# A change to a kernel

A Trainium2 kernel in Tile for eight cores. Each change is traced through the code before it is run; then its result is given, and at the end why.

## The inputs

From the reference program:

~~~python
D_MODEL = 1024
BATCH = 1
SEQ = 512
DEPTH = 2
N_MIXERS = 2
N_SSD_LAYERS = (DEPTH + 1) // 2
N_DSA_LAYERS = DEPTH // 2
EPS = 1e-6
SSD_EXPAND = 2
SSD_D_INNER = SSD_EXPAND * D_MODEL
SSD_HEAD_DIM = 64
SSD_HEADS = SSD_D_INNER // SSD_HEAD_DIM
SSD_GROUPS = 8
SSD_HEADS_PER_GROUP = SSD_HEADS // SSD_GROUPS
SSD_STATE = 128
SSD_CONV = 4
SSD_CHUNK = 128
SSD_GN = SSD_GROUPS * SSD_STATE
SSD_CONV_DIM = SSD_D_INNER + 2 * SSD_GN
SSD_PROJ = SSD_D_INNER + SSD_CONV_DIM + SSD_HEADS
ATT_HEADS = 16
ATT_KV_HEADS = 4
ATT_Q_PER_KV = ATT_HEADS // ATT_KV_HEADS
ATT_HEAD_DIM = 64
IDX_HEADS = 8
IDX_HEAD_DIM = 64
TOPK_MAX = 256
Q_BLOCK = 128
DSA_Q_END = ATT_HEADS * ATT_HEAD_DIM
DSA_K_END = DSA_Q_END + ATT_KV_HEADS * ATT_HEAD_DIM
DSA_V_END = DSA_K_END + ATT_KV_HEADS * ATT_HEAD_DIM
DSA_QI_END = DSA_V_END + IDX_HEADS * IDX_HEAD_DIM
DSA_KI_END = DSA_QI_END + IDX_HEAD_DIM
DSA_PROJ = DSA_KI_END + IDX_HEADS
MOE_GROUPS = 4
MOE_EXPERTS_PER_GROUP = 4
MOE_TOPK = 2
~~~

The reference program's inputs, by name, type and shape, before any split over the cores:

~~~text
x: bfloat16 [1, 512, 1024]
c: bfloat16 [1, 1024]
ada_w: bfloat16 [2, 1024, 6144]
ada_b: bfloat16 [2, 6144]
norm_mix: bfloat16 [2, 1024]
norm_ffn: bfloat16 [2, 1024]
ssd_w_in: bfloat16 [1, 1024, 6176]
ssd_conv_w: bfloat16 [1, 4, 4096]
ssd_conv_b: bfloat16 [1, 4096]
ssd_dt_bias: bfloat16 [1, 32]
ssd_a_log: bfloat16 [1, 32]
ssd_d: bfloat16 [1, 32]
ssd_norm: bfloat16 [1, 2048]
ssd_w_out: bfloat16 [1, 2048, 1024]
dsa_w_in: bfloat16 [1, 1024, 2120]
dsa_q_norm: bfloat16 [1, 64]
dsa_k_norm: bfloat16 [1, 64]
dsa_w_out: bfloat16 [1, 1024, 1024]
moe_w_group: bfloat16 [2, 1024, 4]
moe_b_group: bfloat16 [2, 4]
moe_w_expert: bfloat16 [2, 1024, 16]
moe_b_expert: bfloat16 [2, 16]
moe_w1: bfloat16 [2, 16, 1024, 256]
moe_w3: bfloat16 [2, 16, 1024, 256]
moe_w2: bfloat16 [2, 16, 256, 1024]
~~~

## The kernel

This version passes the check below. Parts that the changes do not touch are left out, as marked.

~~~python
import concourse.bass as bass
from concourse import mybir
from concourse.masks import make_identity
F32 = mybir.dt.float32
BF = mybir.dt.bfloat16
F16 = mybir.dt.float16
FR = mybir.dt.float32r
I32 = mybir.dt.int32
AF = mybir.ActivationFunctionType
ALU = mybir.AluOpType
AX = mybir.AxisListType
ET = mybir.EngineType
G8 = [list(range(8))]
# ... lines 14 to 21 left out
        "moe_w3": (None, e8, None, None),
        "moe_w2": (None, e8, None, None),
    }
def kernel(tc, ins, outs):
    nc = tc.nc
# ... lines 27 to 34 stand in the diff
    def gather(dst, src, pat):
        with tc.collective(replica_groups=G8, shared_outs=[d for d in dst], sems=1) as cc:
            tot = 0
            for d, s, p in zip(dst, src, pat):
                tot += bc(cc, d, s, p, 0)
            cc.wait_inc(cc.sems[0], tot, acquire=[d for d in dst])
    from contextlib import ExitStack
    with ExitStack() as es:
        cst = es.enter_context(tc.sbuf_pool(name="cst", bufs=1))
        ps = es.enter_context(tc.psum_pool(name="ps", bufs=8))
        def bank(shape, dt=F32):
            return ps.tile(shape, dt, name="bank", tag="bank")
        identf = cst.tile([128, 128], F32, name="identf")
        identb = cst.tile([128, 128], BF, name="identb")
        make_identity(nc, identb[:])
        io = cst.tile([128, 624], I32, name="io")
        GP.iota(io[:], pattern=[[1, 624]], base=-112, channel_multiplier=0)
        pc = cst.tile([128, 1], I32, name="pc")
        GP.iota(pc[:], pattern=[[0, 1]], base=0, channel_multiplier=1)
        make_identity(nc, identf[:])
        epsc = cst.tile([128, 1], F32, name="epsc")
        V.memset(epsc[:], EPS)
        ones = cst.tile([128, 128], F32, name="ones")
        V.memset(ones[:], 1.0)
        blk = cst.tile([128, 128], F32, name="blk")
# ... lines 60 to 62 left out
        onek = cst.tile([1, 128], BF, name="onek")
        V.memset(onek[:], 1.0)
        oner = cst.tile([1, 64], BF, name="oner")
        V.memset(oner[:], 1.0)
        sel = cst.tile([4, 512], F32, name="sel")
        GP.memset(sel[:], 1.0)
        GP.affine_select(out=sel[:], in_=sel[:], pattern=[[1, 512]], compare_op=ALU.is_ge, fill=0.0, base=0, channel_multiplier=-128)
        GP.affine_select(out=sel[:], in_=sel[:], pattern=[[-1, 512]], compare_op=ALU.is_ge, fill=0.0, base=127, channel_multiplier=128)
        ntri = cst.tile([128, 4, 128], BF, name="ntri")
        GP.memset(ntri[:], 0.0)
        GP.affine_select(out=ntri[:], in_=ntri[:], pattern=[[0, 4], [1, 128]], compare_op=ALU.is_ge, fill=NEG, base=0, channel_multiplier=-1)
        dsel = cst.tile([128, 128], F32, name="dsel")
        V.tensor_add(dsel[:, 0:64], identf[:, 0:64], identf[:, 64:128])
        V.tensor_copy(dsel[:, 64:128], dsel[:, 0:64])
        maskb = cst.tile([128, 512], F32, name="maskb")
        x0T = cst.tile([128, 8, 64], F32, name="x0T")
        x1T = cst.tile([128, 8, 64], F32, name="x1T")
        modA = [cst.tile([128, 8, 6], F32, name=f"modA{i}") for i in range(2)]
        vT = cst.tile([128, 52], F32, name="vT")
        aM = [cst.tile([128, 8], F32, name=f"aM{i}") for i in range(4)]
# ... lines 83 to 88 stand in the diff
        w2 = wp.tile([128, 2, 2, 1024], BF, name="w2")
        def load_moe(i, eng):
            for e in range(2):
                eng.dma_start(out=w1[:, e], in_=ins["moe_w1"][i, e].rearrange("(k p) f -> p k f", p=128))
                eng.dma_start(out=w3[:, e], in_=ins["moe_w3"][i, e].rearrange("(k p) f -> p k f", p=128))
            for e in range(2):
                eng.dma_start(out=w2[:, e], in_=ins["moe_w2"][i, e].rearrange("(f p) d -> p f d", p=128))
        def mod(i, j):
            return modA[i][:].rearrange("p r j -> p (r j)")[:, 8 * j:8 * j + 8]
        def rsqrt(y, v, n):
            S.activation(y, v, AF.Sqrt, bias=epsc[0:y.shape[0], :], scale=1.0 / n)
            V.reciprocal(y, y)
        pAg = tc.sbuf_pool(name="pA", bufs=1)
        pA = pAg.__enter__()
        t = lambda shape, dt, name, **k: pA.tile(shape, dt, name=name, **k)
# ... lines 104 to 110 stand in the diff
            SY.dma_start(out=x_sb[:, 2 * h:2 * h + 2], in_=xv[:, 2 * h:2 * h + 2])
        adaw = [cst.tile([128, 8, 768], BF, name=f"adaw{i}", tag="adaw") for i in range(2)]
        S.dma_start(out=vrow[40:52, :], in_=ins["ada_b"].rearrange("i (j p) -> (i j) p", p=128))
        S.dma_start(out=vrow[8:24, :], in_=ins["norm_mix"].rearrange("i (k p) -> (i k) p", p=128))
        S.dma_start(out=vrow[24:40, :], in_=ins["norm_ffn"].rearrange("i (k p) -> (i k) p", p=128))
# ... lines 116 to 121 left out
        def load_bc(h):
            k = slice(4 * h, 4 * h + 4)
            SY.dma_start(out=wib[:, k, 512:640], in_=win[:, k, bass.ds(pid * 128 + 4096, 128)])
            SY.dma_start(out=wib[:, k, 640:768], in_=win[:, k, bass.ds(pid * 128 + 5120, 128)])
        SY.dma_start(out=wib[:, :, 768:772], in_=win[:, :, bass.ds(pid * 4 + 6144, 4)])
# ... lines 127 to 129 left out
        def load_conv():
            cw, cbs = ins["ssd_conv_w"][0], ins["ssd_conv_b"]
            SY.dma_start(out=crow[0:4, :], in_=cw[:, bass.ds(pid * 256, 128)])
            SY.dma_start(out=crow[4:8, :], in_=cw[:, bass.ds(pid * 256 + 128, 128)])
            SY.dma_start(out=crow[8:12, :], in_=cw[:, bass.ds(pid * 128 + 2048, 128)])
            SY.dma_start(out=crow[12:16, :], in_=cw[:, bass.ds(pid * 128 + 3072, 128)])
            SY.dma_start(out=crow[16:18, :], in_=cbs[0, bass.ds(pid * 256, 256)].rearrange("(b p) -> b p", p=128))
            SY.dma_start(out=crow[18:19, :], in_=cbs[0:1, bass.ds(pid * 128 + 2048, 128)])
            SY.dma_start(out=crow[19:20, :], in_=cbs[0:1, bass.ds(pid * 128 + 3072, 128)])
            SY.dma_start(out=nrow[:], in_=ins["ssd_norm"][0:1, bass.ds(pid * 256, 256)])
        load_conv()
        h4 = t([4, 3], BF, "h4")
        for q, nm in enumerate(["ssd_dt_bias", "ssd_a_log", "ssd_d"]):
            SY.dma_start(out=h4[:, q:q + 1], in_=ins[nm][0, bass.ds(pid * 4, 4)].rearrange("(t c) -> t c", c=1))
        mloc = [cst.tile([128, 6], F32, name=f"mloc{i}") for i in range(2)]
        wi = cst.tile([128, 8, 772], FR, name="wi", tag="wi")
        xo = t([64, 1024], BF, "xo")
        def load_rest():
# ... lines 148 to 152 left out
            SY.dma_start(out=wib[:, :, 256:512], in_=win[:, :, bass.ds(pid * 256 + 2048, 256)])
            SY.dma_start(out=wib[:, :, 0:256], in_=win[:, :, bass.ds(pid * 256, 256)])
# ... lines 155 to 166 left out
        def warm(n, l, r):
            p = bank([128, 512])
            for _ in range(n):
                mm(p[0:l.shape[1], 0:r.shape[1]], l, r, True, True)
        msg = tc.manual_schedule(engines={ET.PE, ET.DVE, ET.Activation, ET.Pool, ET.SP})
# ... lines 172 to 221 left out
        def ada_fin(i):
            V.scalar_tensor_tensor(aM[2 * i][:], mod(i, 1), 1.0, vT[:, 8 + 8 * i:16 + 8 * i], ALU.add, ALU.mult)
            V.scalar_tensor_tensor(aM[2 * i + 1][:], mod(i, 4), 1.0, vT[:, 24 + 8 * i:32 + 8 * i], ALU.add, ALU.mult)
# ... lines 225 to 233 left out
        rb = t([128, 512], F32, "rb", tag="BT")
# ... lines 235 to 237 left out
        hh = cst.tile([128, 8, 512], FR, name="hh", tag="hh")
# ... lines 239 to 247 left out
        GP.tensor_copy(wi[:, :, 768:772], wib[:, :, 768:772])
        GP.tensor_copy(wi[:, 0:4, 512:640], wib[:, 0:4, 512:640])
        GP.tensor_copy(wi[:, 0:4, 640:768], wib[:, 0:4, 640:768])
        load_rest()
        wout = t([128, 16, 1024], BF, "wout", tag="wout")
        warm(6, identb[:], x_sb[:, 3, 0:512])
        xmul(0)
        ada_fin(0)
# ... lines 256 to 263 left out
        V.tensor_scalar(dd4[:], identf[0:4, 0:4], h4f[:, 2:3], None, ALU.mult)
# ... lines 265 to 267 left out
        S.activation(nA[:], h4f[:, 1:2], AF.Exp)
# ... lines 269 to 271 left out
        S.activation(dum[0:4, :], h4f[:, 0:1], AF.Softplus)
        hmul(7)
        GP.tensor_copy(wi[:, 4:8, 512:640], wib[:, 4:8, 512:640])
        GP.tensor_copy(wi[:, 4:8, 640:768], wib[:, 4:8, 640:768])
        GP.tensor_copy(wi[:, :, 256:512], wib[:, :, 256:512])
        GP.tensor_copy(wi[:, :, 0:256], wib[:, :, 0:256])
# ... lines 278 to 282 left out
        def projs(cols, hook=None):
            out = [bank([128, 512]) for _ in cols]
            for k in range(8):
                for p, (c0, w) in zip(out, cols):
                    mm(p[0:w, :], wi[:, k, c0:c0 + w], hh[:, k, :], k == 0, k == 7)
                if hook and k == 3:
                    hook()
            return out
        def small():
# ... lines 292 to 297 stand in the diff
        for tt in (2, 3):
            for j in range(4):
                V.tensor_scalar(dgc[:, 4 * tt + j, :], identf[:], cT[:, 4 * tt + j:4 * tt + j + 1], None, ALU.mult)
        (px0,) = projs([(256, 128)])
        (px1,) = projs([(384, 128)])
        dtT = t([4, 512], F32, "dtT")
        S.activation(dtT[:], pdt[0:4, :], AF.Softplus, bias=h4f[:, 0:1])
        def conv(tt, u):
            p = bank([128, 512])
            for j in range(4):
                mm(p[:], dgc[:, 4 * tt + j, :], u[:, j:j + 512], j == 0, j == 3)
            return p
        S.copy(us[2][:, 3:515], pB_[:])
        S.copy(us[3][:, 3:515], pC_[:])
        S.copy(us[0][:, 3:515], px0[:])
        dA = t([4, 512], F32, "dA")
        V.tensor_scalar(dA[:], dtT[:], nA[:, 0:1], -1.0, ALU.mult, ALU.mult)
        Acs = t([4, 512], F32, "Acs")
        for c in range(4):
            V.tensor_tensor_scan(Acs[:, 128 * c:128 * c + 128], ones[0:4, :], dA[:, 128 * c:128 * c + 128], 0.0, ALU.mult, ALU.add)
        Re = t([4, 4, 4], F32, "Re")
        V.tensor_mul(Re[:], identf[0:4, 0:4].unsqueeze(1).to_broadcast([4, 4, 4]), Acs[:, 127:512:128].unsqueeze(2).to_broadcast([4, 4, 4]))
        V.tensor_copy(Ahl[0:4, :], Acs[:])
        for tt in (0, 1):
            for j in range(4):
                V.tensor_scalar(dgc[:, 4 * tt + j, :], identf[:], cT[:, 4 * tt + j:4 * tt + j + 1], None, ALU.mult)
# ... lines 324 to 328 left out
        V.tensor_copy(pf[:, 0:1], pc[:])
        V.tensor_scalar(pf[:, 1:2], pf[:, 0:1], 64.0, -64.0, ALU.is_ge, ALU.mult)
        V.tensor_add(pf[:, 0:1], pf[:, 0:1], pf[:, 1:2])
        V.tensor_copy(pf[:, 2:3], pf[:, 0:1])
        for m in range(1, 4):
            V.tensor_scalar(pf[:, 1:2], pf[:, 0:1], 16.0 * m, 112.0, ALU.is_ge, ALU.mult)
            V.tensor_add(pf[:, 2:3], pf[:, 2:3], pf[:, 1:2])
        V.tensor_scalar(iof[:, 0:624], iof[:, 0:624], pf[:, 2:3], NEG, ALU.is_gt, ALU.mult)
        V.tensor_copy(maskb[:], iof[:, bass.ds(112 - pid * 16, 512)])
        BT = t([128, 512], F32, "BT", tag="BT")
# ... lines 339 to 370 left out
        cb = bank([128, 4, 128])
# ... lines 372 to 392 left out
        for cp in range(2):
            r = slice(2 * cp, 2 * cp + 2)
            V.tensor_mul(Xd[:, r], xp[cp][:], cols[:, r, :].unsqueeze(3).to_broadcast([128, 2, 4, 64]))
            for c in (2 * cp, 2 * cp + 1):
                if c < 3:
                    GP.tensor_mul(Xe[:, c], Xd[:, c], decE[:, c, :].unsqueeze(2).to_broadcast([128, 4, 64]))
# ... lines 399 to 401 left out
        for cp in range(2):
            r = slice(2 * cp, 2 * cp + 2)
            V.tensor_mul(XD[:, r], xp[cp][:], dskip[:].unsqueeze(1).unsqueeze(3).to_broadcast([128, 2, 4, 64]))
# ... lines 405 to 408 left out
        prev = t([128, 4, 4, 64], F32, "prev", tag="prev")
# ... lines 410 to 413 left out
        def states(c):
            sp = bank([128, 256])
            mm(sp[:], Bt[:, c, :], Xe[:, c].rearrange("p j d -> p (j d)"), True, True)
            spv[c] = sp[:].rearrange("p (j d) -> p j d", j=4)
        def carry(c):
            if c == 0:
                V.tensor_copy(prev[:, 1], spv[0])
            else:
                GP.tensor_mul(prev[:, c + 1], prev[:, c], chd[:, c, :].unsqueeze(2).to_broadcast([128, 4, 64]))
                V.tensor_add(prev[:, c + 1], prev[:, c + 1], spv[c])
        def ydiag(c):
            yb[c] = bank([128, 2, 256])
            for j in range(4):
                mm(yb[c][:, 0, 64 * j:64 * j + 64], Dm[:, c, j, :], Xd[:, c, j, :], True, True)
        def yoff(c):
            mm(yb[c][:, 1, :], CT[:, 128 * c:128 * c + 128], prev[:, c].rearrange("p j d -> p (j d)"), True, True)
        def yscale(c):
            o = XD[:, 4 + c]
            for j in range(4):
# ... lines 433 to 439 stand in the diff
            S.activation(XD[:, 4].rearrange("p j d -> p (j d)"), y2[:, c], AF.Square, accum_out=ss[:, c:c + 1])
            S.activation(rs[:, c:c + 1], ss[:, c:c + 1], AF.Sqrt, bias=epsc[:], scale=1.0 / 256)
        def yB(c):
            V.reciprocal(rs[:, c:c + 1], rs[:, c:c + 1])
            V.scalar_tensor_tensor(y2[:, c], y2[:, c], rs[:, c:c + 1], nwb[:], ALU.mult, ALU.mult)
            if c % 2 == 0:
                yTb[c // 2] = bank([128, 2, 2, 128])
            for q in range(2):
                PE.transpose(yTb[c // 2][:, c % 2, q, :], y2[:, c, 128 * q:128 * q + 128], identf[:])
        def yC(c):
            yq = yTb[c // 2][:, c % 2].rearrange("p q (s a) -> p s q a", s=8)
            a = slice(16 * (c % 2), 16 * (c % 2) + 16)
            S.copy(ysend[:, c // 2, :, :, 0, a], yq)
            V.tensor_sub(ysend[:, c // 2, :, :, 1, a], yq, ysend[:, c // 2, :, :, 0, a])
        szt = t([128, 4, 256], F32, "szt")
        def zproj(cp):
            p = bank([128, 2, 256])
            for cc_ in range(2):
                c = 2 * cp + cc_
                for k in range(8):
                    mm(p[:, cc_, :], hh[:, k, 128 * c:128 * c + 128], wi[:, k, 0:256], k == 0, k == 7)
            S.activation(szt[:, 2 * cp:2 * cp + 2, :], p[:], AF.Silu)
# ... lines 462 to 465 left out
        S.activation(dum[:], szt[:, 3, 0:1], AF.Sqrt, scale=0.0)
# ... lines 467 to 489 left out
        warm(6, identb[:], wout[:, 0, 0:512])
# ... lines 491 to 495 left out
        warm(14, identb[:], wout[:, 0, 0:512])
        yrecv = t([128, 2, 8, 2, 2, 32], BF, "yrecv", tag="Xe")
        with tc.collective(replica_groups=G8, shared_outs=[yrecv[:, f] for f in range(2)], sems=2) as cc:
            inc = [bc(cc, yrecv[:, f].rearrange("p r t h i -> p r (t h i)"), ysend[:, f].rearrange("p s t h i -> p s (t h i)"), ("rearrange", "R p S f -> S p R f"), f) for f in range(2)]
            for f in range(2):
# ... lines 501 to 507 stand in the diff
        def load_q(q):
            SY.dma_start(out=wq[:, :, 512 * q:512 * q + 512], in_=wdin[:, :, 512 * q:512 * q + 512])
        gate(wix[0:1, 0, 0:2], yrecv[0:1, 1, 0, 0, 0, 0:2])
        SY.dma_start(out=wix[:], in_=wdin[:, :, 1536:2120])
        load_q(2)
# ... lines 513 to 577 stand in the diff
                    mm(rp[:], hl[:, q, k, :], wr[i][:, k, :], k == 0 and q == 0, False)
            mm(rp[:], oner[:], br[i][:], False, True)
            lg = t2([64, 20], F32, "lg")
            V.tensor_copy(lg[:], rp[:])
            sm = t2([64, 40], F32, "sm")
            gm, ng, gs, w21, mxs = sm[:, 0:1], sm[:, 1:2], sm[:, 2:3], sm[:, 3:4], sm[:, 8:16]
            V.tensor_reduce(gm, lg[:, 0:4], axis=AX.X, op=ALU.max)
            V.tensor_scalar(ng, gm, -1.0, None, ALU.mult)
            S.activation(sm[:, 16:20], lg[:, 0:4], AF.Exp, bias=ng, accum_out=gs)
            oh = sm[:, 20:24]
# ... lines 588 to 694 stand in the diff
                for q in range(2):
                    mm(wip[64 * b:64 * b + 64, :], hl[:, q, k, :], wix[:, k, 576:584].rearrange("p (a b c) -> p b c a", a=2, b=2)[:, b], k == 0 and q == 0, k == 7 and q == 1)
        wcol = t2([128, 4], F32, "wcol")
        V.tensor_copy(wcol[:], wip[:])
        wt = t2([128, 4, 128], F32, "wt")
        for q4 in range(4):
            V.tensor_scalar(wt[:, q4, :], dsel[:], wcol[:, q4:q4 + 1], None, ALU.mult)
        kiv = kiall[:].rearrange("p r (c a) -> p c r a", c=4)
        scp = bank([128, 512])
        rls = []
        for q4 in range(4):
            b, pr = q4 // 2, q4 % 2
            rp = bank([128, 512])
            mm(rp[:], qi[64 * b:64 * b + 64, 2 * pr:2 * pr + 2, :].rearrange("p u t -> p (u t)"), kiv[64 * b:64 * b + 64], True, True)
            rl = t2([128, 512], F32, "rl", tag="s", bufs=4)
            if q4 % 2:
                V.tensor_scalar(rl[:], rp[:], 0.0, None, ALU.max)
            else:
                S.activation(rl[:], rp[:], AF.Relu)
# ... lines 714 to 719 stand in the diff
        vp = bank([64, 256])
        for k in range(8):
            for q in range(2):
                mm(vp[:], hl[:, q, k, :], wq[:, k, 1280:1536], k == 0 and q == 0, k == 7 and q == 1)
        qsq = t2([128, 10, 64], F32, "qsq")
        kr = t2([128, 2, 64], F32, "kr")
        S.activation(qsq[:, 8:10, :], kp[:], AF.Square)
        kss = bank([128, 2, 64])
        mm(kss[:], blk[:], qsq[:, 8:10, :], True, True)
        vs = t2([64, 256], BF, "vs")
        S.copy(vs[:], vp[:])
        rsqrt(kr[:], kss[:], 64)
        kpk16 = t2([128, 2, 2, 64], F16, "kpk16")
        for b in range(2):
            h = slice(64 * b, 64 * b + 64)
# ... lines 735 to 742 stand in the diff
            pj(qp[:, u, :], lambda k: wq[:, k, 128 * u:128 * u + 128])
        S.activation(qsq[:, 0:8, :], qp[:], AF.Square)
        qh = t2([128, 8, 64], F16, "qh")
        S.activation(qh[:], qp[:], AF.Copy, scale=qn[:, 0:1])
        qss = bank([128, 8])
        for kv in range(4):
            mm(qss[:, 2 * kv:2 * kv + 2], qsq[:, 2 * kv:2 * kv + 2, :].rearrange("p u t -> p (u t)"), blk[:, 0:128:64], True, True)
        rq = t2([128, 3, 8], F32, "rq")
        scf = t2([128, 512], F32, "scf")
        V.tensor_add(scf[:], scp[:], maskb[:])
        tk = t2([128, 256], F32, "tk")
        V.tensor_copy(tk[0:64, :], scf[0:64, 0:256])
        V.tensor_copy(tk[64:128, :], scf[64:128, 256:512])
        rsqrt(rq[:, 0], qss[:], 64)
        sall = t2([128, 8, 512], F32, "sall", tag="sall")
        k16 = kall[:]
        for kv in range(4):
            kv16 = k16[:, :, 64 * kv:64 * kv + 64].rearrange("p r (c a) -> p c r a", c=4)
            for b in range(2):
                sp = bank([128, 512])
                mm(sp[:], qh[64 * b:64 * b + 64, 2 * kv:2 * kv + 2, :].rearrange("p u t -> p (u t)"), kv16[64 * b:64 * b + 64], True, True)
                S.activation(sall[:, 2 * kv + b, :], sp[:], AF.Copy, scale=rq[:, 0, 2 * kv + b:2 * kv + b + 1])
        for w in (w1, w3):
            gate(w[0:1, :, 0, 0], kall[0:1, 0, 0:2])
        gate(w2[0:1, :, 0, 0], kall[0:1, 0, 0:2])
# ... lines 768 to 774 left out
        V.tensor_copy(Lx[0:64, :], L[64:128, :])
        V.tensor_copy(Lx[64:128, :], L[0:64, :])
        mn = t2([128, 128], F32, "mn")
        V.tensor_tensor(mn[:, 0:127], L[:, 0:127], Lx[:, 0:127][:, ::-1], ALU.min)
        V.tensor_tensor(mn[:, 127:128], L[:, 127:128], Lx[:, 127:128], ALU.max)
        thr = t2([128, 1], F32, "thr")
        V.tensor_reduce(thr[:], mn[:], axis=AX.X, op=ALU.max)
        mb = t2([128, 512], F32, "mb")
        V.tensor_scalar(mb[:], scf[:], thr[:, 0:1], NEG, ALU.is_lt, ALU.mult)
        V.tensor_add(mb[:], mb[:], maskb[:])
        st = t2([128, 3, 8], F32, "st")
        ov = bank([128, 8, 64])
        for n in range(8):
            V.tensor_tensor_reduce(sall[:, n, :], sall[:, n, :], mb[:], -0.125, 3e38, ALU.add, ALU.min, st[:, 0, n:n + 1])
            pb = t2([128, 512], BF, "pb", bufs=3)
            S.activation(pb[:], sall[:, n, :], AF.Exp, bias=st[:, 0, n:n + 1], scale=-1.0, accum_out=st[:, 1, n:n + 1])
            tp = bank([128, 4, 128], BF)
            for c in range(4):
                PE.transpose(tp[:, c, :], pb[:, 128 * c:128 * c + 128], identb[:])
            pt = t2([128, 4, 128], BF, "pt", bufs=3)
            (S.copy if n % 2 else V.tensor_copy)(pt[:], tp[:])
            for c in range(4):
                mm(ov[:, n, :], pt[:, c, :], vall[:, c, 64 * (n // 2):64 * (n // 2) + 64], c == 0, c == 3)
        V.reciprocal(st[:, 2, :], st[:, 1, :])
        on = t2([128, 8, 64], BF, "on")
        V.tensor_mul(on[:], ov[:], st[:, 2, :].unsqueeze(2).to_broadcast([128, 8, 64]))
        tp = bank([128, 4, 128], BF)
        for kv in range(4):
# ... lines 803 to 833 stand in the diff
        ow = out[0].rearrange("(c R a) d -> c a R d", c=4, R=8)
        for c in range(4):
            SY.dma_start(out=ow[c], in_=oall[16 * c:16 * c + 16])
~~~

## The check

Each version is built for the chip and then run in the instruction-level simulator with its race detector on. The run must end, and the outputs must be finite and agree with the reference within bounds. A version can fail by a data race, a semaphore race, a deadlock, NaN or inf, wrong values, a read of memory that it has not written, or a refusal by the build. The simulator fills memory that was never written with NaN and refuses most reads of bytes that still belong to an earlier tile. Tile gives a tile its slot at its first write; tiles of one tag take their slots in the order in which the code first writes them, while other ready work may be reordered; a deadlock over slots is found when the kernel is built.

## Change 1, to the kernel above

~~~diff
--- before.py
+++ after.py
@@ -27,8 +27,8 @@
     V, S, PE, GP, SY = nc.vector, nc.scalar, nc.tensor, nc.gpsimd, nc.sync
     out = outs[0]
     pid = nc.partition_id()
-    def mm(o, l, r, start, stop):
-        PE.matmul(o, l, r, start=start, stop=stop)
+    def mm(o, l, r, start, stop, **kw):
+        PE.matmul(o, l, r, start=start, stop=stop, **kw)
     def bc(cc, d, s, p, q):
         kind, p = p
         return cc.remote_dma_broadcast_einops(d, s, remote_sem=cc.sems[q], sizes={"a": 16} if "(c a)" in p else None, **{kind: p})
@@ -83,6 +83,14 @@
         wr = [cst.tile([128, 8, 20], BF, name=f"wr{i}") for i in range(2)]
         br = [cst.tile([1, 20], BF, name=f"br{i}") for i in range(2)]
         qn = cst.tile([128, 2], F32, name="qn")
+        hsq = cst.tile([128, 8, 64], F32, name="hsq")
+        xa = cst.tile([128, 8, 64], F32, name="xa")
+        aS = cst.tile([128, 8, 64], F32, name="aS")
+        sr = cst.tile([128, 4, 64], F32, name="sr")
+        hx = cst.tile([128, 8, 64], F16, name="hx")
+        shb = [cst.tile([128, 8, 2], BF, name=f"shb{n}") for n in range(3)]
+        selc = cst.tile([2, 256], FR, name="selc")
+        dum = cst.tile([128, 1], F32, name="dum")
         wp = es.enter_context(tc.sbuf_pool(name="wp", bufs=1))
         w1 = wp.tile([128, 2, 8, 256], BF, name="w1")
         w3 = wp.tile([128, 2, 8, 256], BF, name="w3")
@@ -104,7 +112,6 @@
         vrow = t([52, 128], BF, "vrow")
         x_sb = t([128, 4, 1024], BF, "x_sb", tag="xsb")
         xv = ins["x"][0].rearrange("(c p) d -> p c d", p=128)
-        dum = cst.tile([128, 1], F32, name="dum")
         S.activation(dum[:], epsc[:], AF.Silu)
         S.dma_start(out=vrow[0:8, :], in_=ins["c"][0].rearrange("(k p) -> k p", p=128))
         for h in range(2):
@@ -292,6 +299,10 @@
             PE.transpose(tpc[:, 0:20], crow[:], identb[0:20, 0:20])
             mm(dk[:, 256:512], onek[:], nrow[:], True, True)
         pdt, pB_, pC_ = projs([(768, 4), (512, 128), (640, 128)], small)
+        V.tensor_scalar(sr[:, 0].rearrange("p (c a) -> p c a", c=4), rb[:].rearrange("p (c t) -> p c t", c=4)[:, :, bass.ds(pid * 16, 16)], 1.0, None, ALU.min)
+        V.reciprocal(sr[:, 1], sr[:, 0])
+        V.tensor_copy(selc[:], sel[0:2, 0:256])
+        GP.tensor_mul(aS[:], aM[1][:].unsqueeze(2).to_broadcast([128, 8, 64]), sr[:, 0].unsqueeze(1).to_broadcast([128, 8, 64]))
         cT = t([128, 20], F32, "cT")
         V.tensor_copy(cT[:], tpc[:, 0:20])
         dgc = t([128, 16, 128], FR, "dgc", tag="xsb")
@@ -433,7 +444,7 @@
                 S.activation(o[:, j, :], yb[c][:, 1, 64 * j:64 * j + 64], AF.Copy, scale=eA[:, c, j:j + 1])
             GP.tensor_add(XD[:, c], XD[:, c], o)
         yTb = [None] * 2
-        ysend = t([128, 2, 8, 2, 2, 32], BF, "ysend")
+        ysend = t([128, 2, 8, 2, 2, 32], BF, "ysend", tag="prev")
         def yA(c):
             V.tensor_add(y2[:, c], yb[c][:, 0, :], xdf[:, c])
             V.tensor_mul(y2[:, c], y2[:, c], szt[:, c])
@@ -501,7 +512,6 @@
                 cc.wait_inc(cc.sems[f], inc[f], acquire=[yrecv[:, f]])
         wq = cst.tile([128, 8, 1536], BF, name="wq", tag="wi")
         wix = cst.tile([128, 8, 584], BF, name="wix", tag="adaw")
-        wo = cst.tile([128, 8, 1024], BF, name="wo", tag="hh")
         wdin = ins["dsa_w_in"][0].rearrange("(k p) n -> p k n", p=128)
         def gate(dst, src):
             V.tensor_copy(dst, src)
@@ -513,65 +523,94 @@
         load_q(0)
         def load_dsa(src):
             gate(wq[0:1, 0, 512:514], src)
-            gate(wo[0:1, :, 0], src[:, 0:1].to_broadcast([1, 8]))
             load_q(1)
+        def load_wo(src):
+            wo = cst.tile([128, 8, 1024], BF, name="wo", tag="hh")
+            gate(wo[0:1, :, 0], src)
             for b in range(2):
                 SY.dma_start(out=wo[:, 4 * b:4 * b + 4], in_=ins["dsa_w_out"][0].rearrange("(k p) n -> p k n", p=128)[:, 4 * b:4 * b + 4])
-        hsq = cst.tile([128, 8, 64], F32, name="hsq")
-        hxa = cst.tile([128, 8, 64], F32, name="hxa")
-        hsp = cst.tile([128, 4, 64], F32, name="hsp")
-        def stat(x, a, pc):
-            s = slice(2 * pc, 2 * pc + 2)
-            S.activation(hsq[:, s], x[:, s], AF.Square)
-            GP.tensor_mul(hxa[:, s], x[:, s], a[:, s].unsqueeze(2).to_broadcast([128, 2, 64]))
-            V.tensor_add(hsp[:, pc], hsq[:, 2 * pc], hsq[:, 2 * pc + 1])
-        def stat_mm(pc, p):
-            mm(p[:], ones[:], hsp[:, pc], pc == 0, pc == 3)
+            return wo
+        def resid(pc, po, x, g, xo_):
+            sl = slice(2 * pc, 2 * pc + 2)
+            for dd in range(2):
+                d = 2 * pc + dd
+                V.scalar_tensor_tensor(xo_[:, d, :], po[:, dd, :], g[:, d:d + 1], x[:, d, :], ALU.mult, ALU.add)
+            V.tensor_mul(hx[:, sl], xo_[:, sl], aS[:, sl])
+            S.activation(hsq[:, sl], xo_[:, sl], AF.Square)
+        def stat_mm(d, p):
+            mm(p[:], ones[:], hsq[:, d], d == 0, d == 7)
+        def norm(p):
+            S.activation(sr[:, 2], p[:], AF.Sqrt, bias=epsc[:], scale=1.0 / 1024)
+            V.reciprocal(sr[:, 2], sr[:, 2])
+            V.tensor_mul(sr[:, 3], sr[:, 2], sr[:, 1])
+        def scale_next(n):
+            V.tensor_scalar(sr[:, 0], sr[:, 2], 1.0, None, ALU.min)
+            V.reciprocal(sr[:, 1], sr[:, 0])
+            GP.tensor_mul(aS[:], aM[n][:].unsqueeze(2).to_broadcast([128, 8, 64]), sr[:, 0].unsqueeze(1).to_broadcast([128, 8, 64]))
+        def split_sh(n, i, j):
+            V.tensor_copy(shb[n][:, :, 0], mod(i, j))
+            V.tensor_sub(shb[n][:, :, 1], mod(i, j), shb[n][:, :, 0])
+        def proj_out(hall, hst, mms, x, g, xo_):
+            with tc.collective(replica_groups=G8, shared_outs=[hall[:, pc] for pc in range(4)], sems=4) as cc:
+                inc = []
+                for pc in range(4):
+                    po = bank([128, 2, 64])
+                    mms(pc, po)
+                    if pc:
+                        stat_mm(2 * pc - 2, hst)
+                        stat_mm(2 * pc - 1, hst)
+                    resid(pc, po, x, g, xo_)
+                    sl = slice(2 * pc, 2 * pc + 2)
+                    inc.append(bc(cc, hall[:, pc].rearrange("p r k t -> p r (k t)"), hx[:, sl].rearrange("p k t -> p (k t)"), ("repeat", "R p f -> S p R f"), pc))
+                    GP.tensor_mul(xa[:, sl], xo_[:, sl], aS[:, sl])
+                for pc in range(4):
+                    cc.wait_inc(cc.sems[pc], inc[pc], acquire=[hall[:, pc]])
+            stat_mm(6, hst)
+            stat_mm(7, hst)
+            norm(hst)
+        ada_fin(1)
+        split_sh(0, 0, 3)
+        split_sh(1, 1, 0)
+        split_sh(2, 1, 3)
         hst = bank([128, 64])
-        for pc in range(4):
-            po = bank([128, 2, 64])
+        hall = cst.tile([128, 4, 8, 2, 64], F16, name="hallA", tag="hh")
+        def ssd_out(pc, po):
             for dd in range(2):
                 d = 2 * pc + dd
                 for k in range(16):
                     for q in range(2):
                         mm(po[:, dd, :], wout[:, k, 128 * d:128 * d + 128], yrecv[:, :, k // 2, k % 2, q, :], k == 0 and q == 0, k == 15 and q == 1)
-            if pc:
-                stat_mm(pc - 1, hst)
-            for dd in range(2):
-                d = 2 * pc + dd
-                V.scalar_tensor_tensor(x1T[:, d, :], po[:, dd, :], mod(0, 2)[:, d:d + 1], x0T[:, d, :], ALU.mult, ALU.add)
-            stat(x1T, aM[1], pc)
-        stat_mm(3, hst)
-        ada_fin(1)
+        proj_out(hall, hst, ssd_out, x0T, mod(0, 2), x1T)
         V.tensor_copy(qn[:], qnb[:])
-        msg.__exit__(None, None, None)
         pAg.__exit__(None, None, None)
         pB = es.enter_context(tc.sbuf_pool(name="pB", bufs=1))
         t2 = lambda shape, dt, name, **k: pB.tile(shape, dt, name=name, **k)
-        def make_h(p, sh, hl):
-            r = t2([128, 64], F32, "hr")
-            rsqrt(r[:], p[:], 1024)
+        def make_h(sh, hl):
             for f in range(2):
                 s = slice(4 * f, 4 * f + 4)
                 b = sh[:, s].unsqueeze(2).to_broadcast([128, 4, 64])
-                V.tensor_mul(hsq[:, s], hxa[:, s], r[:].unsqueeze(1).to_broadcast([128, 4, 64]))
-                V.tensor_add(hl[:, 0, s, :], hsq[:, s], b)
+                V.tensor_mul(xa[:, s], xa[:, s], sr[:, 3].unsqueeze(1).to_broadcast([128, 4, 64]))
+                V.tensor_add(hl[:, 0, s, :], xa[:, s], b)
             for f in range(2):
                 s = slice(4 * f, 4 * f + 4)
                 b = sh[:, s].unsqueeze(2).to_broadcast([128, 4, 64])
-                (GP if f else V).tensor_add(hsq[:, s], hsq[:, s], b)
-                (GP if f else V).tensor_sub(hl[:, 1, s, :], hsq[:, s], hl[:, 0, s, :])
-        def moe(i, hst):
+                (GP if f else V).tensor_add(xa[:, s], xa[:, s], b)
+                (GP if f else V).tensor_sub(hl[:, 1, s, :], xa[:, s], hl[:, 0, s, :])
+        PIECES = [[0, 1], [2, 3], [4, 5], [6], [7]]
+        EF = [(0, 0), (0, 1), (1, 0), (1, 1)]
+        def moe(i, hall, odt, late):
+            S.activation(dum[:], sr[:, 2, 0:1], AF.Exp, scale=0.0)
+            rbc = t2([128, 512], F32, "rbc")
+            gather([rbc[:]], [sr[:, 3]], [("repeat", "R p f -> S p (R f)")])
+            wbp = bank([128, 8, 2])
+            for n, (e, f) in enumerate(EF):
+                for q, w in enumerate((w1, w3)):
+                    for k in range(8):
+                        mm(wbp[:, 2 * n + q, :], w[:, e, k, 128 * f:128 * f + 128], shb[2 * i][:, k, :], k == 0, k == 7)
             hl = t2([128, 2, 8, 64], F16, "hl", bufs=2)
-            make_h(hst, mod(i, 3), hl)
-            warm(3, identf[:], hxa[:, 0:4].rearrange("p k t -> p (k t)"))
-            hall = [t2([128, 8, 4, 64], F16, f"hall{f}", tag=f"hall{f}") for f in range(2)]
-            with tc.collective(replica_groups=G8, shared_outs=[h[:] for h in hall], sems=2) as cc:
-                inc = [bc(cc, hall[f][:].rearrange("p r k t -> p r (k t)"), hl[:, 0, 4 * f:4 * f + 4, :].rearrange("p k t -> p (k t)"), ("repeat", "R p f -> S p R f"), f) for f in range(2)]
-                for f in range(2):
-                    cc.wait_inc(cc.sems[f], inc[f], acquire=[hall[f][:]])
-            if i == 0:
-                load_dsa(hall[1][0:1, 0, 0, 0:2])
+            make_h(mod(i, 3), hl)
+            wb = t2([128, 8], F32, "wb")
+            V.tensor_reduce(wb[:], wbp[:], axis=AX.X, op=ALU.add)
             rp = bank([64, 20])
             for k in range(8):
                 for q in range(2):
@@ -588,107 +627,138 @@
             V.tensor_scalar(oh, lg[:, 0:4], gm, None, ALU.is_ge)
             V.tensor_scalar(oh, oh, -1.0, -NEG, ALU.add, ALU.mult)
             el = t2([64, 4, 4], F32, "el")
+            elf = el[:].rearrange("p g e -> p (g e)")
             V.tensor_add(el[:], lg[:, 4:20].rearrange("p (g e) -> p g e", g=4), oh.unsqueeze(2).to_broadcast([64, 4, 4]))
-            V.max(mxs, el[:].rearrange("p g e -> p (g e)"))
+            V.max(mxs, elf)
             nv = sm[:, 24:25]
             V.tensor_scalar(nv, mxs[:, 0:1], -1.0, None, ALU.mult)
             S.activation(w21, mxs[:, 1:2], AF.Exp, bias=nv)
+            cm = t2([64, 16], F32, "cm")
+            cm2 = t2([64, 16], F32, "cm2")
+            S.activation(cm2[:], elf, AF.Exp, bias=nv)
             V.scalar_tensor_tensor(gs, w21, 1.0, gs, ALU.add, ALU.mult)
             V.reciprocal(gs, gs)
-            cm = t2([64, 16], F32, "cm")
-            cm2 = t2([64, 16], F32, "cm2")
-            S.activation(cm2[:], el[:].rearrange("p g e -> p (g e)"), AF.Exp, bias=nv)
-            V.tensor_scalar(cm[:], el[:].rearrange("p g e -> p (g e)"), mxs[:, 1:2], gs, ALU.is_ge, ALU.mult)
+            V.tensor_scalar(cm[:], elf, mxs[:, 1:2], gs, ALU.is_ge, ALU.mult)
             V.tensor_mul(cm[:], cm[:], cm2[:])
             cr = t2([2, 8, 64], F32, "cr")
-            def comb():
-                ctp = bank([16, 64])
-                PE.transpose(ctp[:], cm[:], identf[0:64, 0:64])
-                cs = t2([16, 64], F32, "cs")
-                V.tensor_copy(cs[:], ctp[:])
-                gather([cr[:]], [cs[:]], [("rearrange", "R (S e) t -> S e R t")])
+            crr = t2([2, 512], FR, "crr")
             hid = t2([128, 2, 2, 512], F16, "hid")
-            cb = []
-            def finish(e, f, s, p):
-                GP.tensor_mul(s[:], s[:], cb[e][:])
-                V.tensor_mul(hid[:, e, f, :], s[:], p[:])
-            for e in range(2):
-                for f in range(2):
-                    pp = [bank([128, 512]) for _ in range(2)]
-                    for kh in (range(0, 4), range(4, 8)):
-                        for p, w in zip(pp, (w1, w3)):
-                            for k in kh:
-                                mm(p[:], w[:, e, k, 128 * f:128 * f + 128], hall[k // 4][:, :, k % 4, :], k == 0, k == 7)
-                    s = t2([128, 512], F32, "s", tag="s", bufs=4)
-                    S.activation(s[:], pp[0][:], AF.Silu)
-                    if (e, f) == (0, 0):
-                        comb()
-                        first = (s, pp[1])
-                        continue
-                    if (e, f) == (0, 1):
-                        for ee in range(2):
-                            cbp = bank([128, 512])
-                            mm(cbp[:], sel[0:2, 128 * ee:128 * ee + 128], cr[:].rearrange("e r t -> e (r t)"), True, True)
-                            c_ = t2([128, 512], F32, f"cb{ee}")
-                            S.copy(c_[:], cbp[:])
-                            cb.append(c_)
-                        finish(0, 0, *first)
-                    finish(e, f, s, pp[1])
-            return hid
-        def moe_out(i, hid, odt, sink):
-            osend = [t2([128, 8, 2, 64], odt, f"osend{q}") for q in range(4)]
-            orecv = [t2([128, 8, 2, 64], odt, f"orecv{q}") for q in range(4)]
-            with tc.collective(replica_groups=G8, shared_outs=[o[:] for o in orecv], sems=4) as cc:
+            t3 = t2([128, 4, 512], F32, "t3", tag="sall")
+            t1s, cb, cbp = [], [], []
+            for n, (e, f) in enumerate(EF):
+                pp = [bank([128, 512]) for _ in range(2)]
+                if n == 0:
+                    order = [(q, k) for pc in range(4) for q in range(2) for k in (2 * pc, 2 * pc + 1)]
+                else:
+                    order = [(q, k) for q in range(2) for k in range(8)]
+                for q, k in order:
+                    mm(pp[q][:], (w1, w3)[q][:, e, k, 128 * f:128 * f + 128], hall[:, k // 2, :, k % 2, :], k == 0, k == 7)
+                t1 = t2([128, 512], F32, "s", tag="s", bufs=4)
+                V.tensor_mul(t1[:], pp[0][:], rbc[:])
+                S.activation(t1[:], t1[:], AF.Silu, bias=wb[:, 2 * n:2 * n + 1])
+                V.tensor_mul(t3[:, n], pp[1][:], rbc[:])
+                t1s.append(t1)
+                def fin(m):
+                    em, fm = EF[m]
+                    if m % 2:
+                        V.tensor_mul(t1s[m][:], t1s[m][:], cb[em][:])
+                    else:
+                        GP.tensor_mul(t1s[m][:], t1s[m][:], cb[em][:])
+                    V.scalar_tensor_tensor(hid[:, em, fm, :], t3[:, m], wb[:, 2 * m + 1:2 * m + 2], t1s[m][:], ALU.add, ALU.mult)
+                if n == 1:
+                    ctp = bank([16, 64])
+                    PE.transpose(ctp[:], cm[:], identf[0:64, 0:64])
+                    cs = t2([16, 64], F32, "cs")
+                    V.tensor_copy(cs[:], ctp[:])
+                    gather([cr[:]], [cs[:]], [("rearrange", "R (S e) t -> S e R t")])
+                    late(cr)
+                if n == 2:
+                    V.tensor_copy(crr[:], cr[:].rearrange("e r t -> e (r t)"))
+                    for ee in range(2):
+                        p = bank([128, 512])
+                        mm(p[:], selc[:, 128 * ee:128 * ee + 128], crr[:], True, True)
+                        c_ = t2([128, 512], F32, f"cb{ee}")
+                        S.copy(c_[:], p[:])
+                        cb.append(c_)
+                    for m in range(3):
+                        fin(m)
+            fin(3)
+            S.activation(dum[:], t1s[3][:, 0:1], AF.Sqrt, scale=0.0)
+            osend = [t2([128, 8, len(ds_), 64], odt, f"osend{q}") for q, ds_ in enumerate(PIECES)]
+            orecv = [t2([128, 8, len(ds_), 64], odt, f"orecv{q}") for q, ds_ in enumerate(PIECES)]
+            pb = [None] * 8
+            for d in range(4):
+                pb[d] = bank([128, 512])
+            for n, (e, f) in enumerate(EF):
+                for d in range(4):
+                    mm(pb[d][:], w2[:, e, f, 128 * d:128 * d + 128], hid[:, e, f, :], n == 0, n == 3)
+            with tc.collective(replica_groups=G8, shared_outs=[o[:] for o in orecv], sems=5) as cc:
                 inc = []
-                for pc in range(4):
-                    for dd in range(2):
-                        d = 2 * pc + dd
-                        p = bank([128, 512])
-                        n = 0
-                        for e in range(2):
-                            for f in range(2):
-                                mm(p[:], w2[:, e, f, 128 * d:128 * d + 128], hid[:, e, f, :], n == 0, n == 3)
-                                n += 1
-                        o, pv = osend[pc][:, :, dd, :], p[:].rearrange("p (r t) -> p r t", r=8)
+                for q, ds_ in enumerate(PIECES):
+                    for dd, d in enumerate(ds_):
+                        if d >= 4:
+                            pb[d] = bank([128, 512])
+                            for n, (e, f) in enumerate(EF):
+                                mm(pb[d][:], w2[:, e, f, 128 * d:128 * d + 128], hid[:, e, f, :], n == 0, n == 3)
+                        o, pv = osend[q][:, :, dd, :], pb[d][:].rearrange("p (r t) -> p r t", r=8)
                         if d % 2:
                             S.activation(o, pv, AF.Copy, scale=mod(i, 5)[:, d:d + 1])
                         else:
                             V.tensor_scalar(o, pv, mod(i, 5)[:, d:d + 1], None, ALU.mult)
-                    inc.append(bc(cc, orecv[pc][:].rearrange("p r d t -> p r (d t)"), osend[pc][:].rearrange("p s d t -> p s (d t)"), ("rearrange", "R p S f -> S p R f"), pc))
-                for pc in range(4):
-                    cc.wait_inc(cc.sems[pc], inc[pc], acquire=[orecv[pc][:]])
-            for pc in range(4):
-                sink(pc, orecv[pc])
-        msg = tc.manual_schedule(engines={ET.PE})
-        msg.__enter__()
-        hid = moe(0, hst)
+                    inc.append(bc(cc, orecv[q][:].rearrange("p r d t -> p r (d t)"), osend[q][:].rearrange("p s d t -> p s (d t)"), ("rearrange", "R p S f -> S p R f"), q))
+                for q in range(5):
+                    cc.wait_inc(cc.sems[q], inc[q], acquire=[orecv[q][:]])
+            return orecv
+        def late0(cr):
+            load_dsa(cr[0:1, 0, 0:2])
+            scale_next(2)
+        orecv = moe(0, hall, F32, late0)
         hst = bank([128, 64])
-        def sink0(pc, o):
+        kqb = bank([128, 5, 2])
+        for b in range(2):
+            for k in range(8):
+                mm(kqb[64 * b:64 * b + 64, 0, :], wix[:, k, 512:576], shb[1][:, k, :], k == 0, k == 7)
+        for q4 in range(4):
+            for k in range(8):
+                mm(kqb[:, 1 + q4, :], wix[:, k, 128 * q4:128 * q4 + 128], shb[1][:, k, :], k == 0, k == 7)
+        bkq = t2([128, 5], F32, "bkq")
+        V.tensor_reduce(bkq[:], kqb[:], axis=AX.X, op=ALU.add)
+        kq = bank([128, 5, 64])
+        hs = t2([128, 2, 8, 64], F16, "hs")
+        for q, ds_ in enumerate(PIECES):
+            n = len(ds_)
+            s = slice(ds_[0], ds_[0] + n)
             osum = t2([128, 2, 64], F32, "osum", bufs=2)
-            V.tensor_reduce(osum[:], o[:].rearrange("p r d t -> p d t r"), axis=AX.X, op=ALU.add)
-            V.tensor_add(x0T[:, 2 * pc:2 * pc + 2], osum[:], x1T[:, 2 * pc:2 * pc + 2])
-            stat(x0T, aM[2], pc)
-            stat_mm(pc, hst)
-        moe_out(0, hid, F32, sink0)
-        msg.__exit__(None, None, None)
+            V.tensor_reduce(osum[:, 0:n], orecv[q][:].rearrange("p r d t -> p d t r"), axis=AX.X, op=ALU.add)
+            V.tensor_add(x0T[:, s], osum[:, 0:n], x1T[:, s])
+            V.tensor_mul(xa[:, s], x0T[:, s], aS[:, s])
+            S.activation(hsq[:, s], x0T[:, s], AF.Square)
+            V.tensor_copy(hs[:, 0, s], xa[:, s])
+            V.tensor_sub(hs[:, 1, s], xa[:, s], hs[:, 0, s])
+            for k in ds_:
+                for h in range(2):
+                    st_, sp_ = k == 0 and h == 0, k == 7 and h == 1
+                    for b in range(2):
+                        mm(kq[64 * b:64 * b + 64, 0, :], wix[:, k, 512:576], hs[:, h, k, :], st_, sp_, skip_group_check=True)
+                    for q4 in range(4):
+                        mm(kq[:, 1 + q4, :], wix[:, k, 128 * q4:128 * q4 + 128], hs[:, h, k, :], False, sp_, skip_group_check=True)
+                stat_mm(k, hst)
+        norm(hst)
+        kis = t2([128, 64], F32, "kis")
+        V.tensor_mul(kis[:], kq[:, 0, :], sr[:, 3])
+        V.tensor_scalar(kis[:], kis[:], bkq[:, 0:1], None, ALU.add)
+        kiall = t2([128, 8, 64], F32, "kiall")
+        gather([kiall[:]], [kis[:]], [("repeat", "R p f -> S p R f")])
         hl = t2([128, 2, 8, 64], F16, "hl", bufs=2)
-        make_h(hst, mod(1, 0), hl)
+        make_h(mod(1, 0), hl)
+        qi = t2([128, 4, 64], F32, "qi")
+        V.tensor_mul(qi[:], kq[:, 1:5, :], sr[:, 3].unsqueeze(1).to_broadcast([128, 4, 64]))
+        V.tensor_add(qi[:], qi[:], bkq[:, 1:5].unsqueeze(2).to_broadcast([128, 4, 64]))
+        wo = load_wo(kiall[0:1, 0, 0:8])
         def pj(o, cols_ap):
             for k in range(8):
                 for q in range(2):
                     mm(o, cols_ap(k), hl[:, q, k, :], k == 0 and q == 0, k == 7 and q == 1)
-        kip = bank([128, 64])
-        for b in range(2):
-            pj(kip[64 * b:64 * b + 64, :], lambda k: wix[:, k, 512:576])
-        kis = t2([128, 64], F32, "kis")
-        S.copy(kis[:], kip[:])
-        kiall = t2([128, 8, 64], F32, "kiall")
-        gather([kiall[:]], [kis[:]], [("repeat", "R p f -> S p R f")])
-        qip = bank([128, 4, 64])
-        for q4 in range(4):
-            pj(qip[:, q4, :], lambda k: wix[:, k, 128 * q4:128 * q4 + 128])
-        qi = t2([128, 4, 64], F32, "qi")
-        S.copy(qi[:], qip[:])
         wip = bank([128, 4])
         for b in range(2):
             for k in range(8):
@@ -714,6 +784,8 @@
             rls.append(rl)
         for q4 in range(4):
             mm(scp[:], wt[:, q4, :], rls[q4][:], q4 == 0, q4 == 3)
+        msg.__exit__(None, None, None)
+        scale_next(3)
         kp = bank([128, 2, 64])
         for P in range(2):
             pj(kp[:, P, :], lambda k: wq[:, k, 1024 + 128 * P:1152 + 128 * P])
@@ -735,8 +807,8 @@
             V.scalar_tensor_tensor(kpk16[h, :, b, :], kp[h, 0:2, :], qn[h, 1:2], kr[h], ALU.mult, ALU.mult)
         V.tensor_copy(kpk16[64:128, :, 0, :], kpk16[0:64, :, 0, :])
         V.tensor_copy(kpk16[0:64, :, 1, :], kpk16[64:128, :, 1, :])
-        kall = t2([128, 8, 256], F16, "kall", tag="hall0")
-        vall = t2([128, 4, 256], BF, "vall", tag="hall1")
+        kall = t2([128, 8, 256], F16, "kall")
+        vall = t2([128, 4, 256], BF, "vall")
         gather([kall[:], vall[:]], [kpk16[:].rearrange("p P b t -> p (P b t)"), vs[:]], [("repeat", "R p f -> S p R f"), ("repeat", "R (c a) f -> S (R a) c f")])
         qp = bank([128, 8, 64])
         for u in range(8):
@@ -803,31 +875,26 @@
             PE.transpose(tp[:, kv, :], on[:, 2 * kv:2 * kv + 2, :].rearrange("p b e -> p (b e)"), identb[:])
         oT = t2([128, 8, 64], BF, "oT")
         V.tensor_copy(oT[:].rearrange("p k t -> p (k t)"), tp[:].rearrange("p k t -> p (k t)"))
+        msg = tc.manual_schedule(engines={ET.PE, ET.DVE, ET.Activation, ET.Pool})
+        msg.__enter__()
         hst = bank([128, 64])
-        for pc in range(4):
-            po = bank([128, 2, 64])
+        hall = t2([128, 4, 8, 2, 64], F16, "hallB")
+        def att_out(pc, po):
             for dd in range(2):
                 d = 2 * pc + dd
                 for k in range(8):
                     mm(po[:, dd, :], wo[:, k, 128 * d:128 * d + 128], oT[:, k, :], k == 0, k == 7)
-            for dd in range(2):
-                d = 2 * pc + dd
-                V.scalar_tensor_tensor(x1T[:, d, :], po[:, dd, :], mod(1, 2)[:, d:d + 1], x0T[:, d, :], ALU.mult, ALU.add)
-            stat(x1T, aM[3], pc)
-            stat_mm(pc, hst)
-        msg = tc.manual_schedule(engines={ET.PE})
-        msg.__enter__()
-        hid = moe(1, hst)
+        proj_out(hall, hst, att_out, x0T, mod(1, 2), x1T)
+        orecv = moe(1, hall, BF, lambda cr: None)
         ob = t2([64, 8, 128], BF, "ob")
-        fin = {}
-        def sink1(pc, o):
+        for q, ds_ in enumerate(PIECES):
+            n = len(ds_)
             p = bank([64, 2, 128])
-            for dd in range(2):
-                mm(p[:, dd, :], x1T[:, 2 * pc + dd, :], identf[:], True, False)
+            for dd, d in enumerate(ds_):
+                mm(p[:, dd, :], x1T[:, d, :], identf[:], True, False)
                 for r in range(8):
-                    mm(p[:, dd, :], o[:, r, dd, :], identb[:], False, r == 7)
-            V.tensor_copy(ob[:, 2 * pc:2 * pc + 2, :], p[:])
-        moe_out(1, hid, BF, sink1)
+                    mm(p[:, dd, :], orecv[q][:, r, dd, :], identb[:], False, r == 7)
+            V.tensor_copy(ob[:, ds_[0]:ds_[0] + n, :], p[:, 0:n, :])
         msg.__exit__(None, None, None)
         oall = t2([128, 8, 1024], BF, "oall", tag="sall")[0:64]
         gather([oall], [ob[:].rearrange("p k d -> p (k d)")], [("repeat", "R p f -> S p R f")])
~~~

### Trace

1. Hunks, in order.
 - `mm` forwards keywords.
 - `hsq`, `xa`, `aS`, `sr`, `hx`, `shb`, `selc` and `dum` become early `cst` tiles.
 - After `projs(..., small)`, `sr`, `selc` and `aS` are filled.
 - `ysend` takes pA tag "prev".
 - `wo` moves into `load_wo`, tag "hh". `hallA` uses that tag before it.
 - New helpers: `resid`, `norm`, `scale_next`, `split_sh`, `proj_out` (4 semaphores, one `hst` bank).
 - `moe` consumes raw `hx` with the factor `rbc` and bias `wb`, takes `t3` from tag "sall", and sends five `PIECES`.
 - The indexer projections accumulate in one bank, `kq`, with explicit flags.
 - The first manual schedule now ends after `scp`. `kall` and `vall` get their own slots.
 - The second attention half and the output reuse `proj_out` and `moe`.

2. Early reads: who writes `rb`, `aM[1]` and `sel`? `sel` is built by GpSimd at the top. `aM[1]` comes from `ada_fin(0)`, which precedes `hmul(7)`. The lines that fill `rb` are left out. `BT` shares its tag, and its first write comes after the read of `rb` in program order. The slice `[:, :, bass.ds(pid * 16, 16)]` of `[128,4,128]` gives 4×16 = 64 tokens, the (c a) layout of a core. All operands are in SBUF, starting at partition 0.

3. Does `sr` alter the result? `hx = x1*aM*s` with s = `sr[:,0]`. `norm` makes `sr[:,3] = r/s`. The product is x1·aM·r for any positive s, and s ≤ 1 only keeps fp16 small. `scale_next(2)` rewrites slots 0 and 1 and `aS` from the live slot 2, after `xa` of layer 0 is complete. Slot 3, which `make_h` and the `rbc` gather read, changes only at the next `norm`, and Tile orders that write behind those readers. Algebra and lifetimes hold.

4. `ada_fin(1)` and `split_sh` moved ahead of the out projection. Is `modA[1]` there? The old call followed a loop containing no gather, so its writer is earlier. `mod(i,j)` is `[128,8]`, and `shb` receives high and low halves, both columns written before `wbp` reads them.

5. Tag "hh", one slot: `hh` (16384 B), then `hallA` (4·8·2·64·2 = 8192 B), then `wo` (16384 B). `hallA` is first written in `proj_out`. Its last readers are the n=3 matmuls of `moe(0)`. `load_wo` is called after that, gated on `kiall`. Nothing that `moe(0)` needs lies behind `wo`'s write, so no cycle forms. `att_out` reads the returned `wo`.

6. Tag "prev": `prev` is 4·4·64·4 = 4096 B and `ysend` is 2·8·2·2·32·2 = 4096 B. `ysend`'s first write is `yC(0)`; `prev`'s last read is `yoff(3)`. A `yC(0)` placed ahead of `carry(2)` on DVE would block. The calls fall in left-out lines, so their order is not visible; nothing printed puts them that way.

7. `proj_out`, pc=0: two halves of `po`, `resid`, broadcast on semaphore 0. pc=1: `stat_mm(0)` with start, then `stat_mm(1)`. pc=3: 4 and 5. After the loop, 6 and then 7 with stop. `hsq[:,d]` is written by `resid(d//2)` one trip earlier. Each `hx` and `hall` piece is disjoint and has its own semaphore.

8. `moe` maths. `pp` columns run (r,t), as does `rbc` from "S p (R f)". SiLU sees pp·rbc + wb, and `hid = (t3+wb)*t1`, with `t1` already scaled by the expert weight. At n=0 the order visits k=0,1 for both banks, then 2,3, up to 7, so each bank starts at k=0 and stops at k=7. At n=2, `cb` is built and `fin(0..2)` runs; n=3 is followed by `fin(3)`. Four `s` slots hold four live `t1` tiles. `selc` and `crr` are both FR and are written by DVE copies. GpSimd touches only SBUF.

9. Bank count: `hst`, `wbp`, `rp`, two per `pp`, `ctp`, two for the combine. DVE drains each pair in the same trip, and none of those reads depends on a later bank. Then `pb[0..3]` stay open together, and d=4 to 7 reuse drained banks. Afterwards `hst`, `kqb` and `kq` take three. No demand beyond eight appears.

10. Could `kq` lose sums? At k=0,h=0, b=0 starts on partitions 0–63 and b=1 on 64–127. The Trainium skill's PSUM page says that `first_mm` clears the bits of the whole bank over the written quadrants; together they cover all 128 partitions. PE order is manual, so the four q4 matmuls with start False follow, find clear bits in columns 64–319, and overwrite. At h=1 and every later k no start occurs, and all add. b=1's start does not touch quadrants 0 and 1. The accumulation survives. `kqb` and `wbp` run each group to its end before another start clears bits, and data stays.

11. Pieces: widths 2,2,2,1,1. `osend` and `orecv` exist per q with matching widths, five semaphores and five waits. q=0 covers d 0–1; q=2 covers d 4–5, computed inside the loop; q=4 covers d 7. The output loop copies `p[:, 0:n]`, so the unwritten half of a one-wide bank is never read. The same slice guards `osum`.

12. Space in bytes. cst is about 78,800 (wi 24,704, hh 16,384, adaw 12,288, rest about 25,400). wp is 24,576. pB is about 122,500: send/receive 32,768, sall 16,384, `hallB` 8,192, `s` 8,192, `hl`, `hid`, `cb` and `kall` 4,096 each, and the rest. That makes about 225,900 against 229,376 active. The Trainium skill's SBUF page puts about 212,992 as usable once the 16 KiB descriptor scratch is set aside. Does that scratch apply here? No DMA printed is a plain GpSimd `dma_start`, but the printed lines do not settle the reserve. The growth is about 16 KiB: rbc, crr and hs 2,048 each, the kall/vall/hallB exchange 6,144, cst 4,192. The sum fits the full partition and overshoots the reduced one, with some tiles unseen. This stays open.

13. Table warmers: `dum` reads `sr[:,2,0:1]` and `t1s[3][:,0:1]`, both written. `t3`, `sall`, the second `t3` and `oall` follow one another on tag "sall" with all earlier readers done.

14. Weighing: no race, wrong value or unwritten read was found. The riskiest access is the start-less write into `kq[:, 1 + q4, :]`, closed by the two starts on `kq[64 * b:64 * b + 64, 0, :]`. What remains is the SBUF total, which could be refused at build, and next the hidden order behind tag "prev". The forecast is a pass with real doubt about space.

Verdict before the run: it passes the check (chance of passing: 62 in 100).

### Result

The version was refused by the build.

~~~text
ValueError: Not enough space for pool "pB" with 118.75 kb per partition, max_allocated=0 in MemoryType.SB. There was 106.875 kb per partition left
Pool allocated at kernel.py:665
~~~

## Trying a fix

Step 12 found this fault: its pB total is the message's 118.75 kb, against 106.875 kb left after `cst` and `wp`. A repair must free 11.875 kb; `hallB` (8 kb) and `kall` (4 kb) can take the slots of the finished `wq` and `wix`.

~~~diff
--- before.py
+++ after.py
@@ -808,5 +808,5 @@
         V.tensor_copy(kpk16[64:128, :, 0, :], kpk16[0:64, :, 0, :])
         V.tensor_copy(kpk16[0:64, :, 1, :], kpk16[64:128, :, 1, :])
-        kall = t2([128, 8, 256], F16, "kall")
+        kall = cst.tile([128, 8, 256], F16, name="kall", tag="adaw")
         vall = t2([128, 4, 256], BF, "vall")
         gather([kall[:], vall[:]], [kpk16[:].rearrange("p P b t -> p (P b t)"), vs[:]], [("repeat", "R p f -> S p R f"), ("repeat", "R (c a) f -> S (R a) c f")])
@@ -879,5 +879,5 @@
         msg.__enter__()
         hst = bank([128, 64])
-        hall = t2([128, 4, 8, 2, 64], F16, "hallB")
+        hall = cst.tile([128, 4, 8, 2, 64], F16, name="hallB", tag="wi")
         def att_out(pc, po):
             for dd in range(2):
~~~

pB falls by 12 kb to 106.75 kb, 0.125 kb under the limit, and both `cst` slots are already larger, so `cst` does not grow. `wix` is last read for `wip`, before the `kall` gather; `wq` is last read for `qp`, before `hallB`. Neither wait depends on a later write. The margin is thin but exact. The greater risk is a race or deadlock elsewhere, which the refusal hid. Chance of passing: 66 in 100.

The patched version passed the check.

The pass confirms that 12 KiB less in pB is enough and that the two new slot orders build and run clean in the simulator; the patched version was not run on a chip. It cures the fault. "its pB total is the message's 118.75 kb" is loose to the point of error: step 12's total was about 122,500 B, or 119.6 KiB. `kall` now waits for the readers of `wix`, and `hallB` for those of `wq`.

## Why change 1 failed

The rule comes from the Trainium skill's SBUF page: of 224 KiB active per partition, 16 KiB is descriptor scratch, so about 208 KiB is usable for all pools that are open at one time. Before the change, `kall` and `vall` reused the slots "hall0" and "hall1". The change gave them and `hallB` slots of their own and added `rbc`, `crr` and `hs`, while new `cst` tiles shrank what was left for pB.

On a chip. The build refuses this version, so no program exists and nothing reaches a chip.

The trace in hindsight. Step 12 had the deciding sums nearly right. It then asked "Does that scratch apply here?" and left the answer open because "No DMA printed is a plain GpSimd `dma_start`". The skill page takes the 16 KiB off without any such condition.

Held against 212,992 B, its own total of about 225,900 B overshoots by some 12,900 B. Unseen tiles could only have raised the total, so they were no ground for hope. Step 14 then forecast a pass over an overshoot already computed.

Step 4 holds: the old `ada_fin(1)` already read `modA[1]`, and nothing printed between the new place and the old reads of it writes that tile, so its writer comes earlier, though it stands in left-out lines. Step 6's doubt over "prev" was not tested by the refusal, but the patched version keeps that tag and passes, so the hidden order there does not block.

To carry over. When a change adds tiles or splits shared tags in a nearly full SBUF, total the slots of the pools that are open at one time and compare the sum with 208 KiB per partition, not 224, whether or not a GpSimd DMA is printed.
